# A change to a kernel

A Trainium2 kernel in raw Bass. Each change is traced through the code before it is run; then its result is given, and at the end why.

## The inputs

From the reference program:

~~~python
D_MODEL = 1024
BATCH = 1
SEQ = 512
DEPTH = 2
DN_HEADS = 4
DN_DK = 128
DN_DV = 128
DN_CONV = 4
DN_CHUNK = 64
DN_WIDTH = DN_HEADS * DN_DV
POOL_WINDOWS = (2, 4, 8, 16)
POOL_GROUP = 128
POOL_WIDTH = POOL_GROUP * len(POOL_WINDOWS)
SA_HEADS = 4
SA_HEAD_DIM = 128
SA_WIDTH = SA_HEADS * SA_HEAD_DIM
IDX_HEADS = 4
IDX_DIM = 64
TOPK_MAX = 256
Q_BLOCK = 128
ROPE_THETA = 10000.0
NORM_EPS = 1e-6
N_BRANCH = 3
BRANCH_WIDTH = 512
SPLIT_SIZES = (DN_WIDTH, DN_WIDTH, DN_WIDTH, DN_WIDTH, DN_HEADS, DN_HEADS,
               POOL_WIDTH, POOL_WIDTH,
               SA_WIDTH, SA_WIDTH, SA_WIDTH, SA_WIDTH, IDX_HEADS * IDX_DIM, IDX_DIM, IDX_HEADS,
               N_BRANCH * D_MODEL)
IN_WIDTH = sum(SPLIT_SIZES)
DEPTH_2 = 1
N_HEADS = 8
N_KV = 2
HEAD_DIM = 64
HPG = N_HEADS // N_KV
NSA_WIDTH = N_HEADS * HEAD_DIM
KV_WIDTH = N_KV * HEAD_DIM
ROPE_DIM = HEAD_DIM // 4
ROPE_THETA_2 = 500000.0
CMP_BLOCK = 32
CMP_STRIDE = 16
SLC_BLOCK = 64
N_SLC = 16
WINDOW = 512
def setup_inputs(seed=0):
    out = dict(first_inputs(seed))
    for name, value in second_inputs(seed + 1).items():
        if name != "x":
            out[name + "_2"] = value
    return out
def setup_inputs(seed=0):
    import zlib
    import numpy as np
    out = dict(_drawn_inputs(seed))
    spreads = {}
    factors = {'gate_b': 8.0,
     'dn_onorm': 5.524,
     'q_norm': 8.0,
     'k_norm': 8.0,
     'norm1_w_2': 8.0,
     'q_norm_w_2': 8.0,
     'k_norm_w_2': 21.816,
     'phi_k_pos_2': 64.0,
     'phi_v_pos_2': 194.68,
     'conv_b_2': 11.097,
     'lru_ba_2': 64.0,
     'lru_bx_2': 47.536,
     'norm2_w_2': 19.763}
    for name, (base, spread) in spreads.items():
        noise = np.random.default_rng([zlib.crc32(name.encode()), seed]).standard_normal(out[name].shape)
        drawn = base * np.exp(spread * noise) if base else spread * noise
        out[name] = jnp.asarray(drawn.astype(out[name].dtype))
    for name, factor in factors.items():
        out[name] = (out[name] * factor).astype(out[name].dtype)
    return out
~~~

## The kernel

This version passes the check below. Parts that the changes do not touch are left out, as marked.

~~~python
import math
from contextlib import ExitStack
import numpy as np
import concourse.bass as bass
from concourse import mybir
F32 = mybir.dt.float32
F32R = mybir.dt.float32r
ACT = mybir.ActivationFunctionType
ALU = mybir.AluOpType
AXX = mybir.AxisListType.X
T = 512
D = 1024
# ... lines 13 to 16 left out
U = 1024
# ... lines 18 to 101 left out
        elif kind in ("gq", "oq", "q2q", "o2q", "f1q"):
# ... lines 103 to 130 left out
        self.at, self.parts, self.n = {}, [], 0
# ... lines 132 to 134 left out
        self.at[name] = (self.n, self.n + a.shape[1])
# ... lines 136 to 139 left out
def rope_np(seq, dim, theta):
    inv = theta ** (-np.arange(0, dim, 2, dtype=np.float32) / np.float32(dim))
# ... lines 142 to 173 left out
def tables_b():
    c = Packed()
    inv = np.float32(500000.0) ** (-np.arange(8, dtype=np.float32) / np.float32(8))
# ... lines 177 to 192 left out
    at, n = {}, 0
# ... lines 194 to 201 left out
        at[name] = (n, n + k)
        n += k
    return at, n
def pack_columns(I):
    at, n = column_names()
# ... lines 207 to 234 left out
    put("lam", chunks(I["lru_lambda_2"][0]))
# ... lines 236 to 239 left out
    def then_inc(self, sem, n=1):
        return self
NOTHING = Nothing()
SHARED = {
    "pe_heads": "dn_mm tp gl h_g h_kk dn_up on_up qk_up h_w h_kv h_r h_uw sc_w sc_s sc_o on_mm",
# ... lines 245 to 259 stand in the diff
    "dve_compress": "cz cg ck_n kcr",
    "dve_sums": "acc acc2 f_sq f_t",
}
SEM_OF = {step: name for name, steps in SHARED.items() for step in steps.split()}
class Counts:
# ... lines 265 to 279 left out
    def sig(self, name, *key, by=1):
        s = self.sem(name)
        if not name.startswith("free"):
            of = SEM_OF.get(name, name)
            self.n[of] = self.n.get(of, 0) + by
            if self.counting:
                assert (name, key) not in self.value, (name, key)
                self.value[(name, key)] = self.n[of]
        if self.counting:
            assert (name, key) not in self.used, (name, key)
            self.used.add((name, key))
        assert (name, key) in self.value, (name, key)
        return s, by
    def dma(self, name, *key):
        return self.sig(name, *key, by=16)
    def at(self, name, *key):
        return (None, 0) if self.counting else (self.sem(name), self.value[(name, key)])
    def nth(self, name, n):
        return (None, 0) if self.counting else (self.sem(name), n)
# ... lines 299 to 304 left out
    def wait_ge(self, sem, value):
        if self.e is not None and self.passed.get(sem.name, 0) < value:
            self.passed[sem.name] = value
            self.e.wait_ge(sem, value)
    def dma(self, out, in_):
        return NOTHING if self.e is None else self.e.dma_start(out, in_)
class Vec(Lane):
    def tt(self, out, a, b, op):
        return NOTHING if self.e is None else self.e.tensor_tensor(out, a, b, op)
    def ts(self, out, a, s1, op0, s2=None, op1=None):
        if self.e is None:
            return NOTHING
        if s2 is None:
            return self.e.tensor_scalar(out, a, s1, None, op0)
        return self.e.tensor_scalar(out, a, s1, s2, op0, op1)
    def stt(self, out, a, s, b, op0, op1):
        return NOTHING if self.e is None else self.e.scalar_tensor_tensor(out=out, in0=a, scalar=s, in1=b, op0=op0, op1=op1)
    def cp(self, out, a):
        return NOTHING if self.e is None else self.e.tensor_copy(out, a)
# ... lines 324 to 338 left out
    both = False
    def act(self, out, a, func, scale=1.0, bias=None, acc=None):
        if self.e is None:
            return NOTHING
        if func == ACT.Ln and not self.both:
            self.e.preload_act_table_set("natural_log_exp_and_others")
        if func in (ACT.Ln, ACT.Tanh):
            self.both = func == ACT.Ln
        kw = {}
        if bias is not None:
            kw["bias"] = bias
        if acc is not None:
            kw["accum_out"] = acc
        return self.e.activation(out, a, func, scale=scale, **kw)
    def cp(self, out, a):
        return NOTHING if self.e is None else self.e.activation(out, a, ACT.Copy)
    def tables(self):
        self.both = True
# ... lines 357 to 360 left out
        return NOTHING if self.e is None else self.e.matmul(out, lhsT, rhs, start=start, stop=stop, skip_group_check=share)
# ... lines 362 to 409 left out
def build(nc, units, consts, tabA, tabB, cols, poolw, lruw, phi1, phi2, x_in, x_out, cpack, apack, bpack):
# ... lines 411 to 420 left out
    sig, dma, at, nth = bk.sig, bk.dma, bk.at, bk.nth
    def done(*key):
        return at("unit", place[key])
# ... lines 424 to 481 left out
    def f2_bank(d, i):
        return ((0, 1, 2), (6, 7, 3))[d][(0, 1, 0, 2, 0, 1, 0)[i]]
# ... lines 484 to 490 left out
    banks = [ctx.enter_context(nc.psum_tensor(f"bank{i}", [128, 512], F32)) for i in range(8)]
    cst = sb("cst", [128, n_cst])
    identr = sb("identr", [128, 128], F32R)
    spreadr = sb("spreadr", [128, 5], F32R)
    sb("gaps", [128, 120])
    col = sb("col", [128, cols.shape[1]])
    colx = sb("colx", [128, 96])
# ... lines 498 to 521 left out
        L = Tiles()
# ... lines 523 to 525 left out
        L.yA = sb(f"yA{l}", [128, 4, T], stack=lay)
        L.bias3 = sb(f"bias{l}", [128, 256 + 384 + 512], stack=lay)
        L.wi = sb(f"wi{l}", [128, 4, 4], stack=lay)
        L.qi, L.ki = sb(f"qi{l}", [128, 2, T], stack=dn), sb(f"ki{l}", [128, T], stack=dn)
        L.rw = sb(f"rw{l}", [128, T], stack=dn)
        L.tpc = sb(f"tpc{l}", [128, 2, 4, 4], stack=dn)
        L.gcol = sb(f"gcol{l}", [128, 2, 4, 4], stack=dn)
        L.egl = sb(f"egl{l}", [128, 4, 4], stack=dn)
        L.qf, L.kf, L.vf = [sb(f"{n}f{l}", [128, 4, T], stack=dn) for n in "qkv"]
        L.hb2 = sb(f"hb{l}", [128, 24], stack=dn)
        L.aT = sb(f"aT{l}", [128, 4, 4, 128], stack=dtmp)
        L.lT = sb(f"lT{l}", [128, 4, 4, 128], stack=dtmp)
        L.kd = L.lT
        L.ik, L.iks = [L.lT[:, c, :, :].rearrange("p a b -> p (a b)") for c in range(2)]
        L.X0 = sb(f"X0{l}", [128, 4, 4, 128], stack=dtmp)
        L.vn, L.Sx = L.X0[:, 0, :, :], [L.X0[:, 1 + i, :, :] for i in range(2)]
        L.XT0 = sb(f"XT0{l}", [128, 4, 4, 128], stack=dtmp)
        L.Y = [sb(f"Y{e}{l}", [128, T], stack=dtmp) for e in range(2)]
        L.ER = sb(f"ER{l}", [128, 4, T], stack=dtmp)
        L.E, L.R = [L.ER[:, e, :] for e in range(2)], [L.ER[:, 2 + e, :] for e in range(2)]
        kv = sb(f"kv{l}", [128, 4, T], stack=dtmp)
        L.kb, L.vb = [kv[:, e, :] for e in range(2)], [kv[:, 2 + e, :] for e in range(2)]
        L.M, L.inv = kv[:, 0:2, :].rearrange("p a (j i) -> p (a j) i", i=32), kv[:, 2:4, :]
        L.X, L.XT = L.inv[:, 0, :].rearrange("p (i c) -> p i c", c=16), L.inv[:, 1, :].rearrange("p (c i) -> p c i", i=32)
        L.aa4 = L.E + L.R
        L.aa4k = [L.aT[:, c, :, :].rearrange("p a b -> p (a b)") for c in range(4)]
        L.m8s = sb(f"m8s{l}", [128, 8], stack=dtmp)
        L.scs = sb(f"scs{l}", [128, T], stack=dtmp)
        L.cdiag = sb(f"cdiag{l}", [128, 128], stack=dtmp)
        L.mix = [sb(f"mix{f}{l}", [128, T], F32R, stack=dtmp) for f in range(2)]
        L.gx = sb(f"gx{l}", [128, T], F32R, stack=dtmp)
        L.rmix = [L.gx, sb(f"rmix{l}", [128, T], F32R, stack=dtmp)]
# ... lines 558 to 561 left out
        L.rwr = sb(f"rwr{l}", [128, T], F32R, stack=dr)
        sb(f"dr_small{l}", [128, 80], stack=dr)
        sb(f"dr_q{l}", [128, 4, T], stack=dr)
        L.kfr, L.vfr = [sb(f"{n}fr{l}", [128, 4, T], F32R, stack=dr) for n in "kv"]
        sb(f"dr_heads{l}", [128, 24 + 13 * 1024 + 8 + 640], stack=dr)
        L.sq = [nacc, nr] + [sb(f"rsq{i}{l}", [128, T], stack=dr) for i in range(2)]
        dr.close()
        lr = ExitStack()
        L.Lxr = [sb(f"Lxr{l}{i}", [128, T], F32R, stack=lr) for i in range(3)]
        lr.close()
        L.Lx = [sb(f"Lx{l}{i}", [128, T], stack=p3) for i in range(3)]
        L.qs, L.ks = [sb(f"{n}{l}", [128, 4, T], stack=p3) for n in ("qs", "ks")]
        sb(f"gapa{l}", [128, 80], stack=p3)
        L.acc = sb(f"acc{l}", [128, 8, T], stack=p3)
        L.cdg = sb(f"cdg{l}", [128, 128], stack=p3)
        L.pw = sb(f"pw{l}", [128, 4, 128], stack=p3)
        L.m8 = sb(f"m8{l}", [128, 16], stack=p3)
        L.st2 = sb(f"stat{l}", [128, 8], stack=p3)
        L.gt = [sb(f"gt{l}0", [128, T], stack=p3)]
        sb(f"gapy{l}", [128, 104], stack=p3)
        L.yh, L.yl = [sb(f"{n}{l}", [128, 4, T], F32R, stack=p3) for n in ("yh", "yl")]
        L.vs, L.zc = [sb(f"{n}{l}", [128, 4, T], stack=p3) for n in ("vs", "zc")]
        L.Px = sb(f"Px{l}", [128, 5 * 384], stack=p3)
# ... lines 585 to 587 left out
        L.mh, L.ml = [sb(f"{n}{l}", [128, 8, T], F32R, stack=p4) for n in ("mh", "ml")]
# ... lines 589 to 597 left out
    gs = sb("gs", [128, 4, 24], stack=b2)
# ... lines 599 to 635 left out
    xt2 = sb("xt_2", [128, 8, T])
# ... lines 637 to 643 left out
    xts["A"], xts["B"] = xts[1], xt2
# ... lines 645 to 647 left out
    def C(name):
        a, b = cpack.at[name]
        return cst[:, a:b]
# ... lines 651 to 656 left out
    def K(name, i=0, rows=slice(0, 128)):
        return col[rows, names[name][0] + i:names[name][0] + i + 1]
    ident, ones, mean, blk, eps = C("ident"), C("ones"), C("mean"), C("blk"), C("eps")
    lc = colx[:, 8:48]
# ... lines 661 to 667 stand in the diff
    norm_of = {"in": "norm0", 0: "norm1", "A": "nrmA", "B": "nrmB"}
    feeds = {"in": "n0", 0: "n1", "A": "nA", "B": "nB"}
    blocks4 = [(h, b) for h in range(4) for b in range(4)]
# ... lines 671 to 674 left out
    G2 = [slice(0, 64), slice(64, 128)]
    quads = {"in": ("gq", 0), 0: ("gq", 1), "A": ("q2q",), "B": ("f1q",)}
    turn_of = {"in": 4, 0: 1, "A": 1, "B": 1}
    def quad_done(b, *key):
        return done(*key, 3) if b == 3 else at("quad", *key, b)
    def pass_done(k, *key):
        return done(*key, k // 2) if k % 2 else at("pass", *key, k)
# ... lines 682 to 702 left out
    def tensor_program(e):
# ... lines 704 to 711 left out
        def bank(b, *key):
            if held[b]:
                pe.wait_ge(*at(f"free{b}", *held[b]))
            held[b] = key
            bk.turn(f"free{b}", *key)
            return banks[b][:]
# ... lines 718 to 833 left out
        def delta(l):
# ... lines 835 to 873 left out
            def head(h, e):
# ... lines 875 to 877 left out
                pe.wait_ge(*at("h_n", l))
# ... lines 879 to 902 left out
                for i in range(4):
                    pe.mm(o[:, sq4(i)], L.R[e][:, sq4(i)], L.vb[e][:, sq4(i)], True, True)
                    t = pe.mm(o6[:, sq4(i)], L.kb[e][:, sq4(i)], L.R[e][:, sq4(i)], True, True)
                t.then_inc(*sig("h_uw", l, h))
                yield
            def state(n):
                ob = banks[5 + n % 2][:]
                for h in range(4):
                    pe.wait_ge(*at("h_qg", l, h))
                    t = pe.mm(ob[:, sq4(h)], L.Sx[(n - 1) % 2][:, h, :], L.qf[:, h, sq4(n)], False, True, share=True)
# ... lines 913 to 915 left out
            for n in range(4):
                if n > 0:
                    o = bank(4, "vn", l, n)
                    pe.wait_ge(*at("free6", "w", l, 3))
# ... lines 920 to 933 stand in the diff
                for h in range(4):
                    t = pe.mm(ob[:, sq4(h)], L.vn[:, h, :], L.aT[:, h, n, :], h == 0, n == 0, share=True)
                if n == 0:
# ... lines 937 to 940 left out
        def select(l):
            L = layer[l]
            for b in range(1, 4):
                nk = 128 * (b + 1)
                yield from idle(SELECT[b - 1])
                for p in range(2):
                    pe.wait_ge(*at("ki", l))
                    pe.wait_ge(*at("qi", l, p))
                    for e in range(2):
                        r = slice(64 * e, 64 * e + 64)
                        t = pe.mm(bank(2 + e, "sel", l, b, 2 * p + e)[:, 0:nk], L.qi[r, p, sq4(b)], L.ki[r, 0:nk], True, True)
# ... lines 952 to 955 left out
        def front3(l):
            L, g = layer[l], f"n{l}"
            for j in range(4):
                n = take("v", l, j)
                for b in range(4):
# ... lines 961 to 968 left out
                    if j == 3 and b < 3:
                        t.then_inc(*sig("vtok", l, b))
# ... lines 971 to 1234 left out
        def merge3():
            for mp in range(4):
                n = take("nup", mp)
                for j in range(2):
                    m = 2 * mp + j
                    o = bank(4 + m % 4, "nu", m)
                    for k in range(4):
                        pe.wait_ge(*at("yl2", k))
                        t = prod3(o, n, slice(512 * j + 128 * k, 512 * j + 128 * k + 128), yh2[:, k, :], yl2[:, k, :], k == 0, k == 3)
                    t.then_inc(*(sig("nup", m) if j == 0 else sig("unit", n)))
        def second(q, d, i):
            n = take("f2", q, d, i)
            b, op = f2_bank(d, i), ("O1", "V1", "N2", "O2", "T3", "O3", "T4")[i]
            if i in (0, 1, 3):
                bank(b, "f2", q, d, {0: 6, 1: 5, 3: 3}[i])
            else:
                pe.wait_ge(*at("f2_part", q, d, {2: 0, 4: 2, 5: 1, 6: 4}[i]))
            for p in range(2):
                o = banks[b][:, 256 * p:256 * p + 256]
                for k in range(4):
                    pe.wait_ge(*at("fl", q, k, {"O3": "O2", "N2": "T3"}.get(op, op)))
                    xh, xl = f_at(op, k)
                    w = slice(512 * p + 128 * k, 512 * p + 128 * k + 128)
# ... lines 1258 to 1263 stand in the diff
                if key[0] == "f1":
                    for _ in tile(key, hidden_bank(*key[1:]), key, "nB"):
                        pass
# ... lines 1267 to 1289 left out
    def scalar_program(e):
        ac = Act(e)
# ... lines 1292 to 1322 left out
        def norm(w):
            key, g = quads[w], feeds[w]
            rooted, split_k = False, 0
            for j in range(5):
# ... lines 1327 to 1330 left out
                if not rooted and 2 * j >= turn_of[w]:
                    ac.wait_ge(*at("norm_mm", w))
                    ac.act(nr[:], banks[7][:], ACT.Ln, 1.0, eps).then_inc(*sig("free7", "norm", w))
                    ac.wait_ge(*at("free7", "norm", w))
                    ac.act(banks[7][:], nr[:], ACT.Exp, -0.5).then_inc(*sig("nrb", w))
                    ac.act(nr[:], nr[:], ACT.Exp, -0.5).then_inc(*sig("nr", w))
# ... lines 1337 to 1346 left out
        def gate(l, j):
            n, m, g, b = (1, 0, 2)[j // 8], j % 8, gate_at(j), gate_bank(j)
            bias = layer[l].hb2[:, 8 * n + m:8 * n + m + 1]
            if j < 4:
                ac.wait_ge(*at(f"free{j}", "gate", l, j))
                ac.act(tmp[g][:], tmp[g][:], ACT.Tanh, 0.5, bias).then_inc(*sig("gate0", l, j))
            else:
                ac.act(tmp[g][:], banks[b][:], ACT.Tanh, 0.5, bias).then_inc(*sig(f"free{b}", "gate", l, j))
        def front1(l):
# ... lines 1356 to 1360 left out
            for c in range(12):
                b = 4 + (c + 1) % 4
                cv, th = conv_tiles(c)
                ac.wait_ge(*done("p", l, 128 * c))
# ... lines 1365 to 1367 left out
                else:
                    ac.wait_ge(*at("conv_v", l, c - 2, 4))
                ac.act(cv[:], banks[b][:], ACT.Identity, K(f"conv{l}", 4 * c + 3), 0.0).then_inc(*sig("conv_0", l, c))
# ... lines 1371 to 1377 stand in the diff
                ac.act(th[:], cv[:], ACT.Tanh, 0.5).then_inc(*sig("conv_th", l, c))
                if c >= 4:
                    f, h = c // 4 - 1, c % 4
                    ac.wait_ge(*at("conv_v", l, c - 4, 4))
                    ac.act((L.aa4, L.aa4k)[f][h][:], (L.qf, L.kf)[f][:, h, :], ACT.Square, 0.5).then_inc(*sig("dn_sq", l, f, h))
        def proj(l):
            def index_q(c):
# ... lines 1385 to 1387 left out
                ac.wait_ge(*done("p", l, 5128 + 128 * c))
                ac.cp(x[:], banks[c][:]).then_inc(*sig(f"free{c}", "iq", l, c))
                yield
            def row(c):
                L, b, f, x = layer[l], row_bank(c), c // 4, row_tiles(c)[0]
                ac.wait_ge(*done("p", l, 3080 + 128 * c))
# ... lines 1394 to 1413 left out
            def gate_of(j):
                ac.wait_ge(*done(*gate_key(l, j)))
# ... lines 1416 to 1427 left out
        def delta(l):
            L, aa4 = layer[l], layer[l].aa4
            ac.wait_ge(*at("hb2", l))
            yield
            for f in range(2):
                ac.wait_ge(*at("dn_mm", l, f))
                rnorm(aa4[f][:], banks[4 + f][:], 4 + f, ("dn", l, f), "dn_r", l, f)
                ac.wait_ge(*at("dn_r", l, f))
# ... lines 1436 to 1446 stand in the diff
            ac.act(L.egl[:].rearrange("p b c -> p (b c)"), banks[5][:, 0:16], ACT.Exp).then_inc(*sig("egl", l))
            ac.wait_ge(*at("free5", "gl", l))
            ac.act(L.gcol[:, 1, :, :], L.gcol[:, 1, :, :], ACT.Exp).then_inc(*sig("gexp", l, 0))
            ac.act(L.gcol[:, 0, :, :], L.tpc[:, 0, :, :], ACT.Exp).then_inc(*sig("gexp", l, 1))
            yield
            for n in range(5):
                if n < 4:
# ... lines 1454 to 1457 left out
                    ac.act(L.Y[e][:], banks[4 + e][:], ACT.Exp).then_inc(*sig("h_eg", l, n))
                    ac.wait_ge(*at(f"free{4 + e}", "G", l, n))
                    ac.act(L.E[e][:], L.E[e][:], ACT.Exp).then_inc(*sig("h_dt", l, n))
                yield
            yield from idle(INVERSE - BACK + 6)
            ac.wait_ge(*at("inv", l, 31))
            ac.cp(L.XT, L.X.rearrange("p i c -> p c i")).then_inc(*sig("h_xt", l))
            ac.wait_ge(*at("h_xt", l))
            for f in range(2):
                ac.dma(invt_d[:, :, f, :].rearrange("n q c -> (n q) c"), L.inv[64 * f:64 * f + 64, 1, :]).then_inc(*dma("inverses_t", l, f))
# ... lines 1468 to 1475 left out
            def head(h, e):
# ... lines 1477 to 1480 left out
                ac.cp(L.Y[e][:], banks[s][:]).then_inc(*sig(f"free{s}", "W", l, h))
# ... lines 1482 to 1812 left out
        def merge3():
            for m in range(8):
                if m % 2 == 0:
                    take("nup", m // 2)
                ac.wait_ge(*done("c2", 3352 + 128 * 7))
                ac.wait_ge(*at("acc2", m))
                halve("mB", hh, acc2, m)
        def ffn():
            for n, part, jobs, at_edge in slots():
                for q, t in jobs:
                    if q > 0 or t >= 4:
                        x = 8 * q + t - 4
                        ac.wait_ge(*done("f1", q, t))
# ... lines 1826 to 1831 left out
                for q, t in jobs:
                    k, r, s = t // 2, tmp[t % 4], f_scratch(q, t // 2)
                    ac.wait_ge(*(done("f2", q - 1, 1, 6) if q > 0 else done("f1q", 3)))
# ... lines 1835 to 1846 left out
                if part is not None and part[0] == 3:
                    _, d, i = part
                    if i == 4:
                        ac.wait_ge(*at("f2_part", 3, d, 4))
                        ac.dma(x_out[:, 4 * d + 2:4 * d + 4, 256:512], xt2[:, 4 * d + 2:4 * d + 4, 256:512]).then_inc(*dma("out", d, i))
                    elif i == 5:
                        ac.wait_ge(*at(f"free{f2_bank(d, 3)}", "f2", 3, d, 3))
# ... lines 1854 to 1862 stand in the diff
        ac.cp(wh[0][:, 0:half], stage[0][:, 0:half]).then_inc(*sig("hi_first"))
        ac.wait_ge(*at("norm_col"))
        for k in range(8):
            ac.wait_ge(*at(f"x{k - k % 2 if k > 1 else k}", "in"))
            raw_high("in", k)
            if k == 0:
                ac.wait_ge(*at("first1"))
                ac.cp(wh[0][:, half:U], stage[0][:, half:U]).then_inc(*sig("hi", 0))
# ... lines 1871 to 1878 left out
        for l in range(2):
# ... lines 1880 to 1883 left out
            ac.wait_ge(*done("br", l, 0, 3))
            ac.wait_ge(*at("free7", "C", l, 3))
# ... lines 1886 to 1889 left out
        lam = col[:, names["lam"][0]:names["lam"][1]]
        ac.act(lc[:, 0:8], lam, ACT.Abs).then_inc(*sig("lam_a", 0))
        ac.wait_ge(*at("lam_a", 0))
        ac.act(lc[:, 0:8], lc[:, 0:8], ACT.Exp, -1.0).then_inc(*sig("lam_a", 1))
        ac.wait_ge(*at("lam_a", 1))
        ac.act(lc[:, 0:8], lc[:, 0:8], ACT.Ln, 1.0, 1.0).then_inc(*sig("lam_a", 2))
# ... lines 1896 to 1904 left out
    def vector_program(e):
        dv = Vec(e)
# ... lines 1907 to 1916 left out
        def raw_low(w, k):
            dv.wait_ge(*at("xh", w, k))
            dv.stt(raw[w][1][:, k, :], xts[w][:, k, :], K(norm_of[w], k), raw[w][0][:, k, :].bitcast(F32), ALU.mult, ALU.subtract).then_inc(*sig("xl", w, k))
        def norm(w):
            x, g = xts[w], feeds[w]
            dv.wait_ge(*at("nrb", w))
            for k in range(9):
                if k < 8:
# ... lines 1925 to 1927 left out
                    dv.stt(tmp[k % 4][:], x[:, k, :], K(norm_of[w], k), banks[7][:], ALU.mult, ALU.mult).then_inc(*sig("hb", w, k))
# ... lines 1929 to 1931 left out
        def halve(g, low, high, acc, m):
            dv.wait_ge(*at("hh", g, m))
            dv.stt(low[:, m, :], acc[:, m, :], 0.5, high[:, m, :].bitcast(F32), ALU.mult, ALU.subtract).then_inc(*sig("hl", g, m))
# ... lines 1935 to 1946 left out
        def front1(l):
            L = layer[l]
            a, b = names[f"gateb{l}"]
            dv.ts(L.hb2[:], col[:, a:b], 0.5, ALU.mult).then_inc(*sig("hb2", l))
# ... lines 1951 to 1953 left out
                dv.tt(tmp[3 - j][:], banks[j][:], nr[:], ALU.mult).then_inc(*sig(f"free{j}", "gate", l, j))
            dv.set(L.rw[:], 0.0).then_inc(*sig("rw0", l))
            def small(c):
# ... lines 1957 to 1965 stand in the diff
                    index(L.ki[:], L.ik, L.iks, at("swapik", l, 4), "ki", l)
            for c in range(12):
                b = 4 + (c + 1) % 4
                cv, th = conv_tiles(c)
                dv.wait_ge(*at("conv_0", l, c))
                for i in range(1, 4):
                    if i > 1:
                        dv.wait_ge(*at("conv_v", l, c, i - 1))
                    t = dv.stt(cv[:, i:T], banks[b][:, 0:T - i], K(f"conv{l}", 4 * c + 3 - i), cv[:, i:T], ALU.mult, ALU.add)
# ... lines 1975 to 1977 left out
                dv.stt((L.qf, L.kf, L.vf)[c // 4][:, c % 4, :], th[:], 1.0, cv[:], ALU.add, ALU.mult).then_inc(*sig("conv_v", l, c, 4))
        def proj(l):
# ... lines 1980 to 1988 left out
            def row(c):
# ... lines 1990 to 1994 left out
                dv.stt(x[:], x[:], K(f"{w}n{l}"), TA("cosA"), ALU.mult, ALU.mult).then_inc(*sig("qk_n", l, c, 0))
                dv.stt(xs, xs, K(f"{w}swap{l}"), TA("sinA"), ALU.mult, ALU.mult).then_inc(*sig("qk_n", l, c, 1))
# ... lines 1997 to 2008 left out
        def mixed(mix, x, name, *key):
            dv.wait_ge(*at(f"{name}_hi", *key))
            dv.stt(mix[:], mix[:].bitcast(F32), C("later"), x[:], ALU.mult, ALU.subtract).then_inc(*sig(f"{name}_mix", *key))
        def delta(l):
# ... lines 2013 to 2016 left out
            for f in range(2):
# ... lines 2018 to 2021 left out
                for c in range(4):
                    x = (L.qf, L.kf)[f][:, c, :]
                    dv.stt(x, x, 0.5 * (1.0 if f else 128.0 ** -0.5), banks[4 + c][:], ALU.mult, ALU.mult).then_inc(*sig(f"free{4 + c}", "dn_row", l, f, c))
                if f == 0:
                    z1, z2 = L.Y
# ... lines 2027 to 2032 stand in the diff
                    dv.wait_ge(*at("small_v", l, 3))
                    dv.scan(L.rw[R1, :], C("reset")[R1, :], z1[R1, :], 0.0).then_inc(*sig("small_v", l, 4))
                    dv.wait_ge(*at("small_v", l, 4))
# ... lines 2036 to 2055 stand in the diff
                    s, E = 4 + n % 2, f4(L.E[n % 2][:])
                    dv.wait_ge(*at("h_eg", l, n))
# ... lines 2058 to 2072 stand in the diff
            prod, eye = L.E[0][:], L.inv[:, 0, :]
            dv.set(eye, 0.0).then_inc(*sig("inv", l, "zero"))
            dv.wait_ge(*at("inv", l, "zero"))
            dv.set(eye[0:64, 0:256:17], 1.0)
            dv.set(eye[64:128, 256:512:17], 1.0).then_inc(*sig("inv", l, 0))
# ... lines 2078 to 2080 left out
            for q in range(4):
                r = slice(32 * q, 32 * q + 32)
                t = dv.set(L.lT[r, :, :, r], 0.0)
            t.then_inc(*sig("h_n", l))
            dv.wait_ge(*at("blocks_in", l, 1))
            for j in range(31):
                n, w = 31 - j, min(j + 1, 16)
                p = prod[:, 0:n * w].rearrange("p (i c) -> p i c", c=w)
                dv.wait_ge(*at("inv", l, j))
                dv.tt(p, L.M[:, j, j + 1:32].unsqueeze(2).broadcast_to([128, n, w]), L.X[:, j, 0:w].unsqueeze(1).broadcast_to([128, n, w]), ALU.mult).then_inc(*sig("inv", l, "p", j))
                dv.wait_ge(*at("inv", l, "p", j))
                dv.tt(L.X[:, j + 1:32, 0:w], L.X[:, j + 1:32, 0:w], p, ALU.subtract).then_inc(*sig("inv", l, j + 1))
# ... lines 2093 to 2095 left out
            yield from idle(BACK)
            def head(h, e):
                s = 4 + e
                def column(j):
# ... lines 2100 to 2106 stand in the diff
                dv.tt(L.kd[:, h, :, :], f4(banks[6][:]), column(1), ALU.mult).then_inc(*sig("free6", "kt", l, h))
                yield
                for n in range(3):
                    dv.wait_ge(*at("h_r", l, h, n))
                    w = (128, 64, 32)[n]
                    part = lambda ap: ap[0:w, :, 128 - w:128]
                    dv.tt(part(f4(L.R[e][:])), part(L.XT0[:, h, :, :]), part(f4(banks[s][:])), ALU.subtract).then_inc(*sig(f"free{s}", "R", l, h, n))
# ... lines 2114 to 2117 left out
            u4 = L.vf[:].rearrange("p h (b d) -> p h b d", b=4)
            dv.ts(colx[:, 1:2], K(f"onorm{l}"), -0.25, ALU.mult).then_inc(*sig("hn", l))
            for n in range(4):
                if n == 0:
# ... lines 2122 to 2127 stand in the diff
                yield
                if n == 0:
                    dv.wait_ge(*at("sc_s", l, n))
                    dv.cp(L.Sx[0], f4(banks[7][:])).then_inc(*sig("free7", "S", l, n))
                elif n < 3:
# ... lines 2133 to 2135 left out
                    dv.tt(S, L.Sx[(n - 1) % 2], L.egl[:, n, :].unsqueeze(2).broadcast_to([128, 4, 128]), ALU.mult).then_inc(*sig("sc_e", l, n))
                    dv.wait_ge(*at("sc_s", l, n))
                    dv.wait_ge(*at("sc_e", l, n))
                    dv.tt(S, S, f4(banks[7][:]), ALU.add).then_inc(*sig("free7", "S", l, n))
                yield
        def select(l):
            L = layer[l]
            m8, sc = L.m8s[:], L.scs
            for b in range(1, 4):
# ... lines 2145 to 2147 left out
                for h in range(4):
                    o = banks[2 + h % 2][:, 0:nk]
                    dv.wait_ge(*at("sel_r", l, b, h))
                    if h == 0:
                        dv.wait_ge(*at("free4", "tp", l))
                        if b > 1:
                            dv.wait_ge(*at("sel", l, b - 1))
                        dv.ts(s, o, L.wi[:, b, 0:1], ALU.mult).then_inc(*sig("free2", "sel", l, b, h))
                    else:
                        dv.wait_ge(*at(f"free{3 - h % 2}", "sel", l, b, h - 1))
                        dv.stt(s, o, L.wi[:, b, h:h + 1], s, ALU.mult, ALU.add).then_inc(*sig(f"free{2 + h % 2}", "sel", l, b, h))
# ... lines 2159 to 2432 left out
        def nsa():
# ... lines 2434 to 2486 left out
            for c in range(4):
                dv.wait_ge(*at("yh2", c))
                dv.tt(yl2[:, c, :], onT[:, c, :], yh2[:, c, :].bitcast(F32), ALU.subtract).then_inc(*sig("yl2", c))
            yield
        def merge3():
            for m in range(8):
                b, g = 4 + m % 4, kept_tiles[m]
                dv.wait_ge(*at(f"free{m % 2}", "kept", m))
                dv.wait_ge(*(at("nup", m) if m % 2 == 0 else done("nup", m // 2)))
                dv.stt(g[:], g[:], 1.0, banks[b][:], ALU.add, ALU.mult).then_inc(*sig(f"free{b}", "nu", m))
# ... lines 2497 to 2500 left out
                    halve("mB", hl, hh, acc2, m - 1)
            halve("mB", hl, hh, acc2, 7)
        def combine(q, d, i):
# ... lines 2504 to 2509 stand in the diff
            elif q > 0:
                j = {0: 3, 1: 4, 2: 5, 6: 6}[i]
                dv.wait_ge(*(at("f2_part", q - 1, d, 4) if j == 4 else at(f"free{f2_bank(d, j)}", "f2", q - 1, d, j)))
            op = ALU.subtract if i in (1, 4, 6) else ALU.add
            dv.tt(x, x, banks[b][:].rearrange("p (a b) -> p a b", a=2), op).then_inc(
                *(sig(f"free{b}", "f2", q, d, i) if i in (3, 5, 6) else sig("f2_part", q, d, i)))
        def weight_sum(n):
            if n >= n_units or keys[n][0] != "f2" or keys[n][3] not in (1, 2, 4, 5):
                return
            _, q, d, i = keys[n]
            of = lambda a: load_of["f2", q, d, a]
            p = (q, 0) if d else (q - 1, 1)
            if i == 1:
                if q + d > 0:
                    dv.wait_ge(*at("lod", place["f2", *p, 5]))
# ... lines 2525 to 2527 left out
            elif i == 2:
                dv.wait_ge(*landed(of("11")))
                dv.wait_ge(*at("w_sum", q, d, 1))
                if q + d > 0:
                    dv.wait_ge(*at("lod", place["f2", *p, 2]))
# ... lines 2533 to 2536 left out
            else:
                dv.wait_ge(*landed(of("12")))
                dv.wait_ge(*at("w_sum", q, d, 2))
                dv.wait_ge(*at("lod", place["f2", q, d, 1]))
                dv.tt(ws[0][:], ws[1][:], stage_of(of("12"))[:], ALU.add).then_inc(*sig("w_sum", q, d, 5))
        def weight_low(n):
            if n < n_units and by_dve(n):
                dv.wait_ge(*at("hi", n))
                dv.tt(low_of(n)[:], whole_of(n)[:], high_of(n)[:].bitcast(F32), ALU.subtract).then_inc(*sig("lod", n))
        def hidden(q, t):
            k, r, s = t // 2, tmp[t % 4], f_scratch(q, t // 2)
            b = hidden_bank(q, t)
            if q == 0 and t < 4:
                dv.wait_ge(*low("nB", 4 + t))
                dv.wait_ge(*quad_done(t, "f1q"))
                dv.stt(r[:], banks[t][:], 0.0, nr[:], ALU.max, ALU.mult).then_inc(*sig(f"free{t}", "f1", 0, t))
# ... lines 2553 to 2621 left out
        lam = col[:, names["lam"][0]:names["lam"][1]]
# ... lines 2623 to 2649 left out
    def pool_program(e):
# ... lines 2651 to 2716 left out
        half = U // 2
# ... lines 2718 to 2740 left out
    def sync_program(e):
# ... lines 2742 to 2876 left out
        half = U // 2
# ... lines 2878 to 2994 left out
~~~

## The check

Each version is built for the chip and then run in the instruction-level simulator with its race detector on. The run must end, and the outputs must be finite and agree with the reference within bounds. A version can fail by a data race, a semaphore race, a deadlock, NaN or inf, wrong values, a read of memory that it has not written, or a refusal by the build. The simulator fills memory that was never written with NaN and refuses most reads of bytes that still belong to an earlier tile. The race detector takes semaphore waits and drains, with what follows from them, as order. Queue order serves between TensorE's matmuls and transposes, except in the row-tile case below; on another engine it does not order a compute instruction's write after an earlier compute instruction's read, whatever the distance. It also counts as data races, when nothing orders them, two engines on one PSUM bank and 32-partition quadrant, reads included; two matmuls from different row tiles of one tiling mode into one bank and quadrant; and two Pool instructions in which different Q7 cores both read or both write the same 16 partitions, the cores being counted from each operand's start partition. A wait on an engine's compute instruction covers its earlier compute instructions. Most reads of SBUF or PSUM bytes last written under another tensor's name are refused, padding included.

## Change 1, to the kernel above

~~~diff
--- before.py
+++ after.py
@@ -245,15 +245,15 @@
     "pe_rows": "norm_mm qk_mm q2_mm k2_mm pl_mm lru_mm",
     "pe_attend": "sel_mm sp_s sp_t sp_o ns_s ns_t ns_o cm_s cm_t",
     "pe_compress": "ph_mm c_tr c_out ck_mm",
-    "pe_tiles": "vtok vtok2 br nup",
+    "pe_tiles": "vtok vtok2 br nup f2_half",
     "act_small": "small_a lam_a f_sqa",
     "act_heads": "dn_hi on_hi dn_sq dn_r on_sq on_r egl gexp h_eg h_dt h_vb h_xt",
     "act_rows": "pl_p qk_sq qk_r qk_hi q2_sq q2_r k2_sq k2_r conv_0 conv2_0 conv_th zc_a pl_a ga_a gelu_a rec_a",
     "act_attend": "sel_r sp_e ns_e cm_e gs_a",
     "act_compress": "cg_a ck_sq ck_r",
     "pool_zero": "vcz0 sC0",
-    "dve_small": "spreadr colx identr pick rw0 hb2 small_v hn gcol lam kz0 gs",
-    "dve_heads": "dn_mix g_hi g_mix h_e h_n h_k vn0 sc_e inv",
+    "dve_small": "spreadr colx identr pick rw0 hb2 small_v hn lam kz0 gs",
+    "dve_heads": "dn_mix g_hi g_mix h_gb h_n h_k vn0 vnh sc_e inv",
     "dve_rows": "qi ki qk_n qk_o qk_mix q2_n q2r k2_n k2r rope conv_v conv2 gelu rec_v",
     "dve_attend": "top sel sp_r sp_n ns_r ns_n cm_v cm_n",
     "dve_pool": "pl_v pl_m pl_u pl_z yAg",
@@ -661,7 +661,7 @@
     f4 = lambda ap: ap.rearrange("p (a b) -> p a b", a=4)
     wide = lambda ap: ap.unsqueeze(1).broadcast_to([128, 4, 128])
     sq4 = lambda i: slice(128 * i, 128 * i + 128)
-    R0, R1 = slice(0, 4), slice(32, 40)
+    R0, R1, R2 = slice(0, 4), slice(32, 40), slice(0, 40)
     Q4 = [slice(32 * q, 32 * q + 32) for q in range(4)]
     order = [8 * n + m for n in (1, 0, 2) for m in range(8)]
     bias_at = (0, 0, 256, 640)
@@ -920,14 +920,21 @@
                     pe.wait_ge(*at("free7", "S", l, n - 1))
                     for h in range(4):
                         t = pe.mm(o[:, sq4(h)], L.kf[:, h, sq4(n)], L.Sx[(n - 1) % 2][:, h, :], True, True)
+                        if n == 1 and h == 1:
+                            t.then_inc(*sig("sc_w", l, n, "half"))
                     t.then_inc(*sig("sc_w", l, n))
                     if n > 1:
                         state(n - 1)
                 yield
-                pe.wait_ge(*(at("free4", "vn", l, n) if n > 0 else at("vn0", l)))
+                if n == 1:
+                    pe.wait_ge(*at("vnh", l))
+                else:
+                    pe.wait_ge(*(at("free4", "vn", l, n) if n > 0 else at("vn0", l)))
                 if n < 3:
                     Sb = bank(7, "S", l, n)
                     for h in range(4):
+                        if n == 1 and h == 2:
+                            pe.wait_ge(*at("free4", "vn", l, n))
                         t = pe.mm(Sb[:, sq4(h)], L.kd[:, h, n, :], L.vn[:, h, :], True, True)
                     t.then_inc(*sig("sc_s", l, n))
                 ob = bank(5 + n % 2, "yA", l, n)
@@ -1258,6 +1265,8 @@
                     pe.mm(o, high_of(n)[:, w], xh, i in (0, 1, 3) and p == k == 0, False, True)
                     pe.mm(o, high_of(n)[:, w], xl, False, False, True)
                     t = pe.mm(o, low_of(n)[:, w], xh, False, k == 3, True)
+                if p == 0 and (q, d, i) == (3, 1, 6):
+                    t.then_inc(*sig("f2_half"))
             t.then_inc(*sig("unit", n))
         def ffn():
             for key in keys[FF:]:
@@ -1371,7 +1380,6 @@
                 if c == 0:
                     ac.wait_ge(*done("small", l))
                     ac.cp(L.ik[64:128, :], banks[4][64:128, :]).then_inc(*sig("ik", l))
-                    ac.act(L.scs[R0, :], banks[4][R0, :], ACT.Tanh, 0.5).then_inc(*sig("small_a", l, 0))
                 if c < 11:
                     take("p", l, 128 * (c + 1))
                 ac.wait_ge(*at(f"free{b}", "conv", l, c))
@@ -1436,11 +1444,11 @@
                 ac.cp(L.mix[f][:], aa4[f][:]).then_inc(*sig("dn_hi", l, f))
             z1, z2 = L.Y
             ac.wait_ge(*at("small_v", l, 1))
-            ac.act(z2[R1, :], z1[R1, :], ACT.Abs).then_inc(*sig("small_a", l, 1))
+            ac.act(z2[R2, :], z1[R2, :], ACT.Abs).then_inc(*sig("small_a", l, 1))
             ac.wait_ge(*at("small_a", l, 1))
-            ac.act(z2[R1, :], z2[R1, :], ACT.Exp, -1.0).then_inc(*sig("small_a", l, 2))
+            ac.act(z2[R2, :], z2[R2, :], ACT.Exp, -1.0).then_inc(*sig("small_a", l, 2))
             ac.wait_ge(*at("small_a", l, 2))
-            ac.act(z2[R1, :], z2[R1, :], ACT.Ln, 1.0, 1.0).then_inc(*sig("small_a", l, 3))
+            ac.act(z2[R2, :], z2[R2, :], ACT.Ln, 1.0, 1.0).then_inc(*sig("small_a", l, 3))
             ac.act(colx[R1, 0:1], K(f"alog{l}", 0, R1), ACT.Exp).then_inc(*sig("small_a", l, 4))
             yield from idle(6)
             ac.wait_ge(*at("gl", l))
@@ -1854,9 +1862,15 @@
                         ac.wait_ge(*at(f"free{f2_bank(d, 5)}", "f2", 3, d, 5))
                         ac.dma(x_out[:, 4 * d:4 * d + 2, :], xt2[:, 4 * d:4 * d + 2, :]).then_inc(*dma("out", d, i))
                     elif i == 6:
+                        if d == 1:
+                            ac.wait_ge(*at("f2_part", 3, 1, 6))
+                            ac.dma(x_out[:, 6:7, 0:256], xt2[:, 6:7, 0:256]).then_inc(*dma("out", d, i, 0))
+                            ac.wait_ge(*at(f"free{f2_bank(1, 6)}", "f2", 3, 1, 6))
+                            ac.dma(x_out[:, 7:8, 0:256], xt2[:, 7:8, 0:256]).then_inc(*dma("out", d, i, 1))
+                            continue
                         ac.wait_ge(*at(f"free{f2_bank(d, 6)}", "f2", 3, d, 6))
                         ac.dma(x_out[:, 4 * d + 2:4 * d + 4, 0:256], xt2[:, 4 * d + 2:4 * d + 4, 0:256]).then_inc(*dma("out", d, i))
-            ac.wait_ge(*nth("out", 16 * 6))
+            ac.wait_ge(*nth("out", 16 * 7))
         ac.tables()
         half = U // 2
         ac.wait_ge(*at("first0"))
@@ -1957,9 +1971,8 @@
                 if c == 0:
                     dv.wait_ge(*done("small", l))
                     dv.wait_ge(*at("rw0", l))
+                    dv.cp(L.Y[0][0:32, :], banks[4][0:32, :])
                     dv.ts(L.Y[0][R1, :], banks[4][R1, :], K(f"dt{l}", 0, R1), ALU.add).then_inc(*sig("small_v", l, 1))
-                    dv.wait_ge(*at("small_a", l, 0))
-                    dv.ts(L.rw[R0, :], L.scs[R0, :], 1.0, ALU.add, 0.5, ALU.mult).then_inc(*sig("small_v", l, 0))
                     dv.ts(L.rw[64:72, :], banks[4][0:8, :], 1.0 / 16.0, ALU.mult).then_inc(*sig("free4", "small", l))
                 if c == 5:
                     dv.wait_ge(*at("tab", "A"))
@@ -2027,6 +2040,7 @@
                     dv.wait_ge(*at("small_a", l, 3))
                     dv.wait_ge(*at("small_v", l, 1))
                     dv.stt(z1[R1, :], z1[R1, :], 0.0, z2[R1, :], ALU.max, ALU.add).then_inc(*sig("small_v", l, 2))
+                    dv.stt(L.rw[R0, :], z1[R0, :], 0.0, z2[R0, :], ALU.min, ALU.subtract)
                     dv.wait_ge(*at("small_a", l, 4))
                     dv.wait_ge(*at("small_v", l, 2))
                     dv.ts(z1[R1, :], z1[R1, :], colx[R1, 0:1], ALU.mult, -1.0, ALU.mult).then_inc(*sig("small_v", l, 3))
@@ -2036,20 +2050,20 @@
                     dv.cp(L.gx[R1, :], L.rw[R1, :]).then_inc(*sig("g_hi", l))
                     dv.wait_ge(*at("g_hi", l))
                     dv.stt(L.gx[R1, :], L.gx[R1, :].bitcast(F32), C("second")[R1, :], L.rw[R1, :], ALU.mult, ALU.subtract).then_inc(*sig("g_mix", l))
-            gc, beta = L.tpc[:, 0, :, :], L.tpc[:, 1, :, :]
+            gc, gb = L.tpc[:, 0, :, :], L.tpc[:, 1, :, :]
             bv = f4(banks[4][:])
             dv.wait_ge(*at("tp", l))
             dv.cp(gc, bv[:, :, 32:36])
-            dv.cp(beta, bv[:, :, 0:4])
+            dv.cp(gb, bv[:, :, 0:4])
             dv.cp(L.wi[:], bv[:, :, 68:72]).then_inc(*sig("free4", "tp", l))
             yield
             yield
             yield
+            dv.wait_ge(*at("free4", "tp", l))
+            dv.tt(gb, gc, gb, ALU.subtract).then_inc(*sig("h_gb", l))
+            dv.wait_ge(*at("h_gb", l))
             dv.wait_ge(*at("egl", l))
-            dv.wait_ge(*at("free4", "tp", l))
-            dv.tt(L.gcol[:, 1, :, :], f4(banks[5][:, 0:16]), gc, ALU.subtract).then_inc(*sig("free5", "gl", l))
-            dv.wait_ge(*at("gexp", l, 1))
-            dv.tt(L.gcol[:, 1, :, :], L.gcol[:, 1, :, :], beta, ALU.mult).then_inc(*sig("gcol", l))
+            dv.tt(L.gcol[:, 1, :, :], f4(banks[5][:, 0:16]), gb, ALU.subtract).then_inc(*sig("free5", "gl", l))
             yield
             for n in range(5):
                 if n < 4:
@@ -2058,15 +2072,13 @@
                     if n > 1:
                         dv.wait_ge(*at("free7", "l", l, n - 2))
                     for i in range(4):
-                        t = dv.stt(E[:, i, :], banks[s][:, sq4(i)], gc[:, i, n:n + 1], C("decay"), ALU.subtract, ALU.add)
+                        t = dv.stt(E[:, i, :], banks[s][:, sq4(i)], gb[:, i, n:n + 1], C("decay"), ALU.subtract, ALU.add)
                     t.then_inc(*sig(f"free{s}", "G", l, n))
                 if n > 0:
                     h = n - 1
                     E = f4(L.E[h % 2][:])
                     dv.wait_ge(*at("h_dt", l, h))
-                    dv.tt(E, E, beta[:, :, h:h + 1].broadcast_to([128, 4, 128]), ALU.mult).then_inc(*sig("h_e", l, h))
                     dv.wait_ge(*at("h_kk", l, h))
-                    dv.wait_ge(*at("h_e", l, h))
                     for out, b, free in ((L.aT, 6, "a"), (L.lT, 7, "l")):
                         dv.tt(out[:, h, :, :], f4(banks[b][:]), E, ALU.mult).then_inc(*sig(f"free{b}", free, l, h))
                 yield
@@ -2100,7 +2112,7 @@
                     return L.gcol[:, j, :, h:h + 1].broadcast_to([128, 4, 128])
                 yield
                 dv.wait_ge(*at("h_kv", l, h))
-                dv.wait_ge(*at("gcol", l))
+                dv.wait_ge(*at("gexp", l, 1))
                 if h > 1:
                     dv.wait_ge(*at("h_uw", l, h - 2))
                 dv.tt(f4(L.kb[e]), f4(banks[6][:]), column(0), ALU.mult)
@@ -2122,6 +2134,12 @@
                     dv.wait_ge(*at("free4", "u", l, 2))
                     dv.wait_ge(*at("free6", "w", l, 3))
                     dv.cp(L.vn, u4[:, :, n, :]).then_inc(*sig("vn0", l))
+                elif n == 1:
+                    vb4 = f4(banks[4][:])
+                    dv.wait_ge(*at("sc_w", l, n, "half"))
+                    dv.tt(L.vn[:, 0:2, :], u4[:, 0:2, n, :], vb4[:, 0:2, :], ALU.subtract).then_inc(*sig("vnh", l))
+                    dv.wait_ge(*at("sc_w", l, n))
+                    dv.tt(L.vn[:, 2:4, :], u4[:, 2:4, n, :], vb4[:, 2:4, :], ALU.subtract).then_inc(*sig("free4", "vn", l, n))
                 else:
                     dv.wait_ge(*at("sc_w", l, n))
                     dv.tt(L.vn, u4[:, :, n, :], f4(banks[4][:]), ALU.subtract).then_inc(*sig("free4", "vn", l, n))
@@ -2504,6 +2522,13 @@
             b = f2_bank(d, i)
             m, c = (4 * d, 4 * d + 2)[i in (1, 4, 6)], (0, 256)[i in (1, 2, 4, 5)]
             x = xt2[:, m:m + 2, c:c + 256]
+            if (q, d, i) == (3, 1, 6):
+                dv.wait_ge(*at("f2_half"))
+                dv.wait_ge(*at(f"free{b}", "f2", 2, 1, 6))
+                dv.tt(x[:, 0, :], x[:, 0, :], banks[b][:, 0:256], ALU.subtract).then_inc(*sig("f2_part", q, d, i))
+                dv.wait_ge(*done("f2", q, d, i))
+                dv.tt(x[:, 1, :], x[:, 1, :], banks[b][:, 256:512], ALU.subtract).then_inc(*sig(f"free{b}", "f2", q, d, i))
+                return
             dv.wait_ge(*done("f2", q, d, i))
             if i in (3, 4, 5):
                 dv.wait_ge(*at("f2_part", q, d, {3: 0, 4: 1, 5: 2}[i]))
~~~

### Trace

1. The hunks in order.
 - SHARED: `f2_half` joins `pe_tiles`; `gcol` leaves `dve_small`; `h_e` leaves `dve_heads`, and `h_gb` and `vnh` join it.
 - `R2 = slice(0, 40)`.
 - PE `delta`, n = 1: a signal `("sc_w", l, 1, "half")` after h = 1 on bank 4, a wait on `vnh`, and a wait on `free4` before h = 2 of the bank 7 products.
 - PE `second`: `f2_half` after p = 0 of (3, 1, 6).
 - ACT `front1`: the Tanh into `L.scs` goes, with `small_a` key 0.
 - ACT `delta`: Abs, Exp and Ln over `R2` instead of `R1`.
 - ACT `ffn`: the (3, 1, 6) output is split into two DMAs, and the final count becomes 16 * 7.
 - DVE `front1`: a copy of bank 4 rows 0 to 31 into `Y[0]`; the write of `rw[R0]` goes.
 - DVE `delta`: `rw[R0]` is now min(z, 0) minus the Ln term, `gb` replaces `beta`, `h_gb` is new, and the multiplications by beta go.
 - DVE `head`: `gexp` 1 replaces `gcol`. DVE state at n = 1 is two halves. DVE `combine` for (3, 1, 6) is two halves.

2. Is the log form of beta the same value? sigmoid(z) = exp(min(z,0) - ln(1+exp(-|z|))). `z2` holds the ln term after Abs, Exp(-1.0) and Ln(1.0, 1.0). `L.rw[R0, :] = min(z1,0) - z2` is therefore log beta. After the transpose, `gb = gc - log beta`. `E` becomes row - gc + log beta + decay, and its Exp carries beta. `gcol[:,1]` becomes gl - gc + log beta, and `gexp` 0 gives the old product. The algebra agrees.

3. Are the rows that ACT now reads written? `z1` rows 0 to 31 come from the new `dv.cp`, rows 32 to 39 from the following `dv.ts`, which carries `small_v` 1; ACT waits on that, and a wait covers earlier instructions of the engine. The copy takes all 32 rows of bank 4, including rows past R0. The matmul that fills them is not printed, although rows 64 to 127 and 32 to 39 of it are already read. Row 0 with 40 partitions is an ordinary operand start.

4. Is `rw[R0]` ready for its reader? Its `stt` has no signal, but DVE's `small_v` 3 and 4 come later on the same engine. It reads `z2`, covered by `small_a` 3. The overwritten `rw0` zeroing was waited on in `front1`. The PE transpose that reads `rw` is left out.

5. Waits removed with blocks: `small_a` 0, `h_e`, `gcol`. In `gcol`'s place `gexp` 1 follows `gexp` 0 on ACT, so both `gcol` columns are covered at `head`. `gb` is updated in place after `free4 tp`, and `h_gb` orders it before `gcol` and the `stt` loop. `h_e` guarded only the deleted multiply; `h_dt` still covers E. Any omitted waiter on a deleted key is not visible.

6. State step, n = 1. Earlier reads of `L.vn` by PE (n = 0's `sc_s` and `ob` products) precede the "half" matmul in PE order, and matmuls complete in program order, so overwriting `vn[:, 0:2]` has no hazard. On the PE side, h = 0, 1 wait for `vnh`, h = 2 waits for `free4 vn`. No cycle: DVE needs `sc_w` full, and PE issues it before waiting on `vnh`.

7. Same step, the bank. PE has `o = bank(4, "vn", l, 1)` and issues four products: `sq4(0)`, `sq4(1)` with the half signal, then `sq4(2)` and `sq4(3)` with columns 256 to 511. DVE does `dv.wait_ge(*at("sc_w", l, n, "half"))` and then reads `vb4[:, 0:2, :]`, columns 0 to 255 of `banks[4]`. Does anything hold h = 2 and 3 until that read ends? PE has no wait between h = 1 and h = 3; its first wait on `vnh` is after the loop and the `yield`. Does anything hold DVE until h = 3 is done? Its wait on the full `sc_w` stands only before its second `tt`. So a TensorE write and a VectorE read of one bank, all four quadrants, are unordered. Disjoint columns do not help: the Trainium skill's PSUM page says that a collision goes by bank and 32-partition quadrant, and that disjoint columns of one bank still raise it. The detector counts the pair likewise. Bank 4 is 512 fp32, exactly one 2 KiB bank, so the halves cannot lie in different banks.

8. Could the omitted count machinery merge the half with the full value? `sc_w` lies on `pe_heads`; each `sig` adds 1, so the half is value v and the full is v + 1. `wait_ge` at v passes before h = 3. No hidden order arises from the shared semaphore.

9. `f2` tail. `f2_bank(1, 6)` is (6, 7, 3)[0] = 6. PE signals after p = 0 (12 products, columns 0 to 255), then issues 12 products to columns 256 to 511 of bank 6. DVE waits `f2_half` and reads `banks[6][:, 0:256]`. PE's p = 1 waits are on `fl` keys for the operands only, already met in p = 0. This is the same conflict a second time, once, at the end of the kernel.

10. Other counts. Output DMAs: d = 0 gives 3, d = 1 gives 2 + 2, total 7, matching 16 * 7. Row 6 waits on `f2_part` (3, 1, 6), a new unique key, since i = 6 signalled only `free6` before. Row 7 waits on `free6`. That part closes. DVE's wait on `free6` for (2, 1, 6) retains the previous partial's ordering.

11. Weighing. The arithmetic of the gate change holds, and the printed waits show no cycle and no illegal operand. The bank 4 overlap in the state step at n = 1 occurs in each layer, is unordered on every schedule, and is met before the bank 6 overlap of the tail. The forecast is a data race report on PSUM bank 4 between a matmul of h = 2 or 3 and the first half subtraction on VectorE.

Verdict before the run: it fails with a data race (chance of passing: 4 in 100).

### Result

The version failed with a data race.

~~~text
PsumBankConflict: PSUM bank conflict (core 0): DVE READ(bank4) and the earlier PE WRITE(bank4) both use PSUM bank 4, partitions 0-31, and nothing orders them: the earlier instruction is PE instruction #1345 and engine DVE is only synchronized with PE instructions through #1343.
Prior Instruction I-2645 :  PE Matmult out=[dt.float32@bank4_set+384:[[512, 128], [1, 128]]] in=[dt.float32@X00_set+896:[[2048, 128], [1, 128]], dt.float32@kf0_set+1664:[[2048, 128], [1, 128]]] start_tensor_calc=True stop_tensor_calc=True tile_size=(128, 128) tile_position=(0, 0)  update:S[s_pe_heads]++1
Current Instruction I-12092 : DVE TensorTensor wait:S[s_pe_heads]>=41 out=[dt.float32@X00_set:[[2048, 128], [1, 256]]] in=[dt.float32@vf0_set+128:[[2048, 128], [512, 2], [1, 128]], dt.float32@bank4_set:[[512, 128], [1, 256]]] op=AluOpType.subtract  update:S[s_dve_heads]++1
~~~

## Trying a fix

Step 7 found it: PE #1345 (I-2645), at offset 384, is the h = 3 product; I-12092, waiting for s_pe_heads >= 41, is ordered only through #1343, h = 1. Step 9's bank 6 twin is mended too; both first halves need whole-bank completion.

~~~diff
--- before.py
+++ after.py
@@ -246,5 +246,5 @@
     "pe_attend": "sel_mm sp_s sp_t sp_o ns_s ns_t ns_o cm_s cm_t",
     "pe_compress": "ph_mm c_tr c_out ck_mm",
-    "pe_tiles": "vtok vtok2 br nup f2_half",
+    "pe_tiles": "vtok vtok2 br nup",
     "act_small": "small_a lam_a f_sqa",
     "act_heads": "dn_hi on_hi dn_sq dn_r on_sq on_r egl gexp h_eg h_dt h_vb h_xt",
@@ -921,6 +921,4 @@
                     for h in range(4):
                         t = pe.mm(o[:, sq4(h)], L.kf[:, h, sq4(n)], L.Sx[(n - 1) % 2][:, h, :], True, True)
-                        if n == 1 and h == 1:
-                            t.then_inc(*sig("sc_w", l, n, "half"))
                     t.then_inc(*sig("sc_w", l, n))
                     if n > 1:
@@ -1266,6 +1264,4 @@
                     pe.mm(o, high_of(n)[:, w], xl, False, False, True)
                     t = pe.mm(o, low_of(n)[:, w], xh, False, k == 3, True)
-                if p == 0 and (q, d, i) == (3, 1, 6):
-                    t.then_inc(*sig("f2_half"))
             t.then_inc(*sig("unit", n))
         def ffn():
@@ -2137,7 +2133,6 @@
                 elif n == 1:
                     vb4 = f4(banks[4][:])
-                    dv.wait_ge(*at("sc_w", l, n, "half"))
+                    dv.wait_ge(*at("sc_w", l, n))
                     dv.tt(L.vn[:, 0:2, :], u4[:, 0:2, n, :], vb4[:, 0:2, :], ALU.subtract).then_inc(*sig("vnh", l))
-                    dv.wait_ge(*at("sc_w", l, n))
                     dv.tt(L.vn[:, 2:4, :], u4[:, 2:4, n, :], vb4[:, 2:4, :], ALU.subtract).then_inc(*sig("free4", "vn", l, n))
                 else:
@@ -2524,8 +2519,7 @@
             x = xt2[:, m:m + 2, c:c + 256]
             if (q, d, i) == (3, 1, 6):
-                dv.wait_ge(*at("f2_half"))
+                dv.wait_ge(*done("f2", q, d, i))
                 dv.wait_ge(*at(f"free{b}", "f2", 2, 1, 6))
                 dv.tt(x[:, 0, :], x[:, 0, :], banks[b][:, 0:256], ALU.subtract).then_inc(*sig("f2_part", q, d, i))
-                dv.wait_ge(*done("f2", q, d, i))
                 dv.tt(x[:, 1, :], x[:, 1, :], banks[b][:, 256:512], ALU.subtract).then_inc(*sig(f"free{b}", "f2", q, d, i))
                 return
~~~

DVE now reads bank 4 after all four products and bank 6 after both p passes. The split still lets PE use the first two heads of vn, writing bank 7, while DVE finishes the others, and row 6 leave before row 7. Both removed keys lose signal and wait together, and no new cycle appears. The remaining risk is a fault the early stop hid, in the log-beta path or in left-out lines. Chance of passing: 87 in 100.

The patched version passed the check.

The run bears out that waiting for the whole of bank 4 removes the reported race, and it reports none on bank 6; the patched version was not run on a chip. The patch cures the fault. It gives up the first subtraction's overlap with the later products, but keeps the split subtractions and output DMAs. `both first halves need whole-bank completion` is too strict: holding the second half's matmuls until the first subtraction has read the bank would order the pair as well. The bank 6 hunk was not tested alone.

## Why change 1 failed

The deciding rule, from the check and the Trainium skill's PSUM page, goes by bank and 32-partition quadrant, not by bytes. Before the change DVE waited for the full `sc_w` and for the `f2` unit, so each whole bank was written before it was read.

A run on a chip can be harmed: that page says colliding accesses raise `PSUM_COLLISION`, and colliding readers mostly get wrong data. Whether these accesses would overlap in time was not run.

The trace in hindsight. The forecast of a data race on bank 4 was right. Step 7 decided it, and step 8 rightly excluded help from the shared semaphore.

The bank 6 conflict of step 9 was not reached by the failing run; the patched version drops `f2_half` and waits for the whole unit. It keeps the log form of beta, the `R2` rows and the removal of `small_a` 0, `h_e` and `gcol`, so the doubts of steps 3, 4 and 5 over left-out lines are settled for this check.

To carry over. When a change signals part of a PSUM tile early so that another engine can start on it, check whether the remaining matmuls go to the same bank and any of the same quadrants. Disjoint columns do not separate them; a different bank or different quadrants do, and so does a wait for the last matmul, or one that holds the remaining matmuls until the other engine's access is done.
